# A change to a kernel

A Trainium2 kernel in raw Bass for eight cores. Each change is traced through the code before it is run; then its result is given, and at the end why.

## The inputs

From the reference program:

~~~python
D_MODEL = 1024
BATCH = 1
SEQ = 1024
DEPTH = 1
SSM_EXPAND = 2
SSM_D_INNER = SSM_EXPAND * D_MODEL
SSM_HEAD_DIM = 64
SSM_HEADS = SSM_D_INNER // SSM_HEAD_DIM
SSM_GROUPS = 8
SSM_STATE = 128
SSM_CONV = 4
SSM_CHUNK = 256
SSM_XBC = SSM_D_INNER + 2 * SSM_GROUPS * SSM_STATE
SC_WIDTH = D_MODEL
SC_CONV = 3
D_IN_PROJ = SSM_D_INNER + SSM_XBC + SSM_HEADS + 4 * SC_WIDTH
SPLIT_Z = SSM_D_INNER
SPLIT_XBC = SPLIT_Z + SSM_XBC
SPLIT_DT = SPLIT_XBC + SSM_HEADS
SPLIT_SCB = SPLIT_DT + SC_WIDTH
SPLIT_SCC = SPLIT_SCB + SC_WIDTH
SPLIT_SCX = SPLIT_SCC + SC_WIDTH
N_BRANCH = 2
DN_ALPHA = (2 * DEPTH) ** 0.25
DN_BETA = (8 * DEPTH) ** -0.25
LN_EPS = 1e-5
RMS_EPS = 1e-5
DT_MIN = 1e-3
DT_MAX = 1e-1
kernel_name = "hybrid_ssd_shortconv_gated_merge"
_drawn_inputs = setup_inputs
def setup_inputs(seed: int = 0) -> dict:
    key = jax.random.key(seed)
    ks = jax.random.split(key, 20)
    f32 = jnp.float32
    nrm = lambda k, shape, sc: jax.random.normal(k, shape, f32) * sc
    u_dt = jax.random.uniform(ks[7], (DEPTH, SSM_HEADS), f32)
    dt0 = jnp.exp(u_dt * (math.log(DT_MAX) - math.log(DT_MIN)) + math.log(DT_MIN))
    dt_bias = dt0 + jnp.log(-jnp.expm1(-dt0))
    return {
        "x": nrm(ks[0], (BATCH, SEQ, D_MODEL), 1.0),
        "c": nrm(ks[1], (BATCH, D_MODEL), 1.0),
        "w_mod": nrm(ks[2], (DEPTH, D_MODEL, 3 * D_MODEL), 0.5 * D_MODEL ** -0.5),
        "b_mod": nrm(ks[3], (DEPTH, 3 * D_MODEL), 0.01),
        "w_in": nrm(ks[4], (DEPTH, D_MODEL, D_IN_PROJ), D_MODEL ** -0.5),
        "conv_ssm_w": nrm(ks[5], (DEPTH, SSM_CONV, SSM_XBC), SSM_CONV ** -0.5),
        "conv_ssm_b": nrm(ks[6], (DEPTH, SSM_XBC), 0.01),
        "dt_bias": dt_bias,
        "a_log": jnp.log(jax.random.uniform(ks[8], (DEPTH, SSM_HEADS), f32, 1.0, 16.0)),
        "d_skip": 1.0 + nrm(ks[9], (DEPTH, SSM_HEADS), 0.1),
        "ssm_norm_w": 1.0 + nrm(ks[10], (DEPTH, SSM_D_INNER), 0.1),
        "conv_sc_w": nrm(ks[11], (DEPTH, SC_CONV, SC_WIDTH), SC_CONV ** -0.5),
        "w_branch_a": nrm(ks[12], (DEPTH, SSM_D_INNER, D_MODEL), DN_BETA * SSM_D_INNER ** -0.5),
        "w_branch_b": nrm(ks[13], (DEPTH, SC_WIDTH, D_MODEL), DN_BETA * SC_WIDTH ** -0.5),
        "w_gate": nrm(ks[14], (DEPTH, D_MODEL, N_BRANCH * D_MODEL), D_MODEL ** -0.5),
        "b_gate": nrm(ks[15], (DEPTH, N_BRANCH * D_MODEL), 0.01),
        "w_out": nrm(ks[16], (DEPTH, D_MODEL, D_MODEL), DN_BETA * D_MODEL ** -0.5),
        "ln_g": 1.0 + nrm(ks[17], (DEPTH, D_MODEL), 0.1),
        "ln_b": nrm(ks[18], (DEPTH, D_MODEL), 0.01),
    }
def setup_inputs(seed=0):
    import zlib
    import numpy as np
    out = dict(_drawn_inputs(seed))
    spreads = {}
    factors = {'b_mod': 8.0,
     'conv_ssm_b': 8.0,
     'd_skip': 8.0,
     'ssm_norm_w': 6.386,
     'b_gate': 30.065,
     'ln_b': 5.848}
    for name, (base, spread) in spreads.items():
        noise = np.random.default_rng([zlib.crc32(name.encode()), seed]).standard_normal(out[name].shape)
        drawn = base * np.exp(spread * noise) if base else spread * noise
        out[name] = __import__('jax').numpy.asarray(drawn.astype(out[name].dtype))
    for name, factor in factors.items():
        out[name] = (out[name] * factor).astype(out[name].dtype)
    return out
~~~

## The kernel

This version passes the check below. Parts that the changes do not touch are left out, as marked.

~~~python
import numpy as np
import concourse.bass as bass
from concourse import mybir
F32 = mybir.dt.float32
F32R = mybir.dt.float32r
ALU = mybir.AluOpType
ACT = mybir.ActivationFunctionType
N_CORES = 8
P = 128
SEQ = 1024
D = 1024
KT = D // P
CH = SEQ // P
OWN = SEQ - P
HALF = 512
QUARTER = 256
INNER = 2 * D
GROUPS = 8
GW = INNER // GROUPS
HEADS = 32
HPG = HEADS // GROUPS
HD = INNER // HEADS
HALO = 4
WIN = P + HALO
LN_EPS = 1e-5
RMS_EPS = 1e-5
ALPHA = 2.0 ** 0.25
X_COL = INNER
B_COL = X_COL + INNER
C_COL = B_COL + GROUPS * P
DT_COL = C_COL + GROUPS * P
SCB_COL = DT_COL + HEADS
SCC_COL = SCB_COL + D
SCX_COL = SCC_COL + D
SCG_COL = SCX_COL + D
CONV_W = 0
CONV_B = CONV_W + 4 * 32
SC_W = CONV_B + 32
B_MOD = SC_W + 3 * 8
NORM_W = B_MOD + 16
C_VEC = NORM_W + 16
MASK = C_VEC + 8
N_PAR = MASK + CH
R_DTB, R_ALOG, R_DSKIP, R_GATE = 0, HEADS, 2 * HEADS, 3 * HEADS
R_MOD = R_GATE + 2 * D
R_LNG = R_MOD + D
R_LNB = R_LNG + D
R_C = R_LNB + D
N_ROWS = R_C + D
RAW, RING = 3, 5
TAIL_RAW = 4
AHEAD = RING - 1
CV = 2
X_BY_SCALAR = 5
MOD_RING = 2
WIN_RING = 3
LO_PARTS = 2
LO_COLS = HALF // LO_PARTS
def schedule():
    own = {
        3: ([("C", 1)], [("SG", 0)]), 4: ([("SCC", 1)], [("SCX", 1)]), 5: ([], [("SB", 0)]),
        6: ([("C", 2)], [("SG", 1)]), 7: ([("SCC", 2), ("WA", 0)], [("WA", 1), ("SCX", 2)]), 8: ([], [("Z", 1)]),
        9: ([("C", 3)], [("SB", 1)]), 10: ([("SCC", 3), ("WA", 2)], [("WA", 3), ("SCX", 3)]), 11: ([], [("GT", 2)]),
        12: ([("C", 4)], []), 13: ([("SCC", 4), ("WA", 4)], [("WA", 5), ("SCX", 4)]), 14: ([], [("Z", 2)]),
        15: ([("C", 5)], []), 16: ([("SCC", 5), ("WA", 6)], [("WA", 7), ("SCX", 5)]), 17: ([], [("GT", 3)]),
        18: ([("C", 6)], [("SCC", 6)]), 19: ([("SCC", 7), ("WA", 8)], [("WA", 9), ("SCX", 6)]), 20: ([], [("Z", 3)]),
        21: ([("WA", 10), ("C", 7)], [("SCX", 7), ("WA", 11)]), 22: ([], [("GT", 1)]),
    }
    gate_mods = {5: (0,), 7: (1,), 8: (2,), 10: (3,), 11: (4,), 13: (5,), 14: (6,), 16: (7,), 17: (8,)}
    between = {16: [("qT", 0)], 19: [("gate", 0)], 22: [("qT", 1)]}
    jobs = [("first", 0), ("lo", ("P", 2, 0)), ("tap", 0), ("tap", 1),
            ("dt", 0), ("conv", 0), ("conv", 1), ("P", 2), ("dtT", 0), ("Q", 2), ("T", 0),
            ("tap", 2), ("C", 0), ("SCC", 0), ("decay", 0), ("hi", ("P", 3, 0)),
            ("conv", 2), ("Z", 0), ("T", 1), ("SCX", 0)]
    for i in range(3, 3 * GROUPS - 1):
        g, r = divmod(i, 3)
        jobs += [("P", i)] + (between.get(i, []) if r else [("A", g - 1)]) + [("Q", i), ("T", i - 1), ("tap", i)]
        jobs += own[i][0] + [("conv", i)] + own[i][1]
        jobs += [("mod", m) for m in gate_mods.get(i, ())] + [(("state", "y", "yT")[r], g - 1)]
        jobs += [("rms", g - 1)] if r == 2 else []
    i, g = 3 * GROUPS - 1, GROUPS - 1
    jobs += [("rms", g - 1), ("P", i), ("yT", g - 1), ("Q", i), ("tap", i), ("hi", ("WA", 2 * g - 1, 0)), ("conv", i),
             ("T", i - 1), ("WA", 2 * g - 2), ("GT", 0), ("T", i), ("WA", 2 * g - 1), ("A", g),
             ("state", g), ("WB", 0), ("y", g), ("WB", 1), ("yT", g), ("rms", g), ("WB", 2), ("WA", 2 * g), ("mix", 0),
             ("WB", 3), ("mT", 0), ("WA", 2 * g + 1), ("mix", 1), ("WO", 0), ("mT", 1), ("WO", 2), ("WO", 1), ("WO", 3)]
    return jobs
WINDOWS = ("C", "SCC", "SCX")
N_UNITS = {"first": 2, "P": 1, "Z": 4, "SG": 4, "SB": 4, "GT": 4,
           "WB": 2, "WA": 1, "WO": 2}
WHOLE = ("WB", "WO")
N_TFILLS = {"dt": 2, "dtT": 1, "decay": 1, "T": 2, "A": 1, "state": 1, "y": 1, "yT": 1, "qT": 1, "mT": 1, "gate": 2}
N_OFILLS = {"C": 1, "SCC": 1, "SCX": 1, "Z": 1, "SG": 1, "SB": 1, "GT": 1, "WB": 1, "WA": 1, "WO": 1}
def numbered():
    unit, tfill, ofill = {}, {}, {}
    n = t = o = 0
    for job in schedule():
        unit[job], tfill[job], ofill[job] = n, t, o
        n += N_UNITS.get(job[0], 0)
        t += N_TFILLS.get(job[0], 0)
        if job[0] in ("WB", "WO") and job[1] % 2:
            ofill[job] = ofill[(job[0], job[1] - 1)]
        else:
            o += N_OFILLS.get(job[0], 0)
    return unit, tfill, ofill, n
def tile_kind(i):
    return divmod(i, 3)
def conv_tile(i):
    g, r = tile_kind(i)
    return 16 + g if r == 0 else 2 * g + r - 1
def build(nc, x, par_in, rows_in, w_mod, w_mod_gate, w_dt, w_units, w_windows, out):
    jobs = schedule()
    unit, tfill, ofill, n_units = numbered()
    vector_units = [unit[(i[0], i[1])] + i[2] for kind, i in jobs if kind == "lo"]
    whole_units = [unit[job] + k for job in jobs if job[0] in WHOLE for k in range(N_UNITS[job[0]])]
    def lo_by_vector(n):
        return n in vector_units
    def slot_before(n):
        return max(m for m in range(n % RING, n, RING) if m not in whole_units)
    def split_count(n):
        return sum(m not in whole_units for m in range(n + 1))
    def lo_value(n):
        return sum(lo_by_vector(m) == lo_by_vector(n) and m not in whole_units for m in range(n + 1))
    top = [1152]
    def place(name, shape, dt=F32, at=None):
        size = (4 * int(np.prod(shape[1:])) + 31) // 32 * 32
        where = top[0] if at is None else at
        if at is None:
            top[0] += size
        return nc.alloc_sbuf_tensor_at(name, shape, dt, offset=where)
# ... lines 130 to 138 left out
    cv = place("cv", [P, CV, SEQ])
    bt_at = top[0]
    bt = place("bt", [P, CH - 1, P])
    xw_at = top[0]
    xw = place("xw", [P, CH, GW])
    xt_at = top[0]
    xt = place("xt", [P, CH, D])
    sz = place("sz", [P, INNER], at=xt_at)
    tg = place("tg", [P, 2 * D], at=xt_at + 8192)
    ya = place("ya", [P, D], at=xt_at + 16384)
    q = place("q", [P, D], at=xt_at + 20480)
    acc_g = place("acc_g", [P, D], at=xt_at + 24576)
    v_sc = place("v_sc", [P, KT, P], at=xt_at + 28672)
    h_f = place("h_f", [P, KT, P])
    b_scale1 = place("b_scale1", [P, KT], at=xw_at + 7488)
# ... lines 154 to 170 left out
    uf = place("uf", [P, 2, SEQ], at=cv_at)
# ... lines 172 to 177 left out
    tz = place("tz", [P, HALF])
    ident = place("ident", [P, P])
    tri = place("tri", [P, P])
    strict = place("strict", [P, P])
    strict_r = place("strict_r", [P, P], F32R)
    ones = place("ones", [P, P])
    par = place("par", [P, N_PAR])
    mhalf = place("mhalf", [P, CH])
    ms = place("ms", [P, CH])
    heads_row = place("heads_row", [P, 3 * HEADS])
    exp_a = place("exp_a", [P, HEADS], at=xw_at + 7168)
    dt_m = place("dt_m", [P, CH, HEADS])
    a_t = place("a_t", [P, CH, HEADS], at=small_at + 9 * 1024)
# ... lines 191 to 212 left out
    x_own = place("x_own", [P, D], at=u_at + 8192)
    lng_b = place("lng_b", [P, D], at=u_at + 20480)
    lnb_b = place("lnb_b", [P, D], at=u_at + 28672)
    pair = [nc.alloc_psum_tensor(f"pair{k}", [P, SEQ], F32) for k in range(2)]
    tbs = nc.alloc_psum_tensor("tbs", [P, SEQ], F32)
    tb = [tbs[:, HALF * k:HALF * (k + 1)] for k in range(2)]
    ows = nc.alloc_psum_tensor("ows", [P, SEQ], F32)
    ow = [ows[:, HALF * k:HALF * (k + 1)] for k in range(2)]
    last_columns = tb[tfill[("mT", 0)] % 2][:, 0:QUARTER]
    S = nc.alloc_semaphore
    consts = S("consts")
    par_in_s, heads_in, wdt_in = S("par_in"), S("heads_in"), S("wdt_in")
    x_in = [S(f"x_in{k}") for k in range(CH)]
    mod_in = [S(f"mod_in{k}") for k in range(MOD_RING)]
    raw_in = [S(f"raw_in{k}") for k in range(RAW + TAIL_RAW)]
    win_in, win_used = [S(f"win_in{k}") for k in range(WIN_RING)], S("windows_multiplied")
    uwin_s = S("u_window_copied")
    hi_done, lo_pool, lo_vec = S("hi_done"), S("lo_by_pool"), S("lo_by_vector")
    wdt_hi_s, wdt_lo_s = S("wdt_hi_done"), S("wdt_lo_done")
    used = S("units_multiplied")
    t_filled, t_free = S("t_filled"), [S("t_free0"), S("t_free1")]
    o_free = [S("o_free0"), S("o_free1")]
    ln_s, var_s, root_s, rstd_s = S("ln_steps"), S("variance_and_eps"), S("inverse_root"), S("rstd_ready")
    xn_act, xn_vec, xn_pool = S("x_normed_act"), S("x_normed_vec"), S("x_normed_pool")
    sc_in, c_in, c_bank_s = [[S(f"w_sc_in{k}_{a}") for a in range(2)] for k in range(KT)], S("c_row_in"), S("c_broadcast")
    mod_ready, gate_s, b1_s = S("mod_ready"), S("gate_steps"), S("scale_bias_plus_one")
    x_filled, uf_s, um_s, uhi_s = S("x_filled"), S("u_written"), S("u_masked"), S("u_hi")
    ulo_pool, ulo_vec = S("u_lo_by_pool"), S("u_lo_by_vector")
    tap_s, conv_s, silu_s = S("first_tap"), S("taps_added"), S("tile_ready")
    dt_sum_s, dts, dta, exp_a_s = S("dt_parts_added"), S("dt_steps"), S("dt_act_steps"), S("exp_a_ready")
    bo_s = S("b_own_copied")
    c_s, c_ready, v_s = S("c_taps"), S("c_ready"), S("v_steps")
    am_s = S("am_ready")
# ... lines 246 to 249 left out
    bg_in, x_own_in, late_in, last_s = S("gate_block_bias_in"), S("x_own_in"), S("late_in"), S("last_columns")
# ... lines 251 to 253 left out
    GT_ORDER = [i for kind, i in jobs if kind == "GT"]
# ... lines 255 to 257 left out
    def raw_slot(n):
        m = n - tail
        if m < 0:
            return n % RAW
        turn = m % (RAW + TAIL_RAW)
        return RAW + turn if turn < TAIL_RAW else (tail - RAW + turn - TAIL_RAW) % RAW
    def raw_loads(n):
        return sum(raw_slot(m) == raw_slot(n) for m in range(n + 1))
    def raw_unit(n):
        slot = raw_slot(n)
        if slot < RAW:
            return raw[:, slot, :].rearrange("p (j c) -> p j c", j=2)
        return raw_tail[:, 2 * (slot - RAW):2 * (slot - RAW) + 2, 0:HALF]
    def hi_unit(n):
        return w_hi[:, n % RING, :].rearrange("p (j c) -> p j c", j=2)
    def lo_unit(n):
        return w_lo[:, n % RING, :].rearrange("p (j c) -> p j c", j=2)
    def last_unit(job):
        return unit[job] + N_UNITS[job[0]] - 1
    def wait_used(eng, job):
        eng.wait_ge(used, last_unit(job) + 1)
    def wait_window(eng, job):
        eng.wait_ge(win_used, win_count(job) + 1)
    def wait_t(eng, t):
        eng.wait_ge(t_filled, t + 1)
    def wait_t_read(eng, t):
        eng.wait_ge(t_free[t % 2], t // 2 + 1)
    def wait_o_read(eng, o):
        eng.wait_ge(o_free[o % 2], o // 2 + 1)
    def wait_lo(eng, n):
        eng.wait_ge(lo_vec if lo_by_vector(n) else lo_pool, lo_value(n))
    def x_bank(kt):
        return pair[1] if kt == 1 else tbs
    def u_steps(kt, h):
        return 2 * kt + h + 1
    def wait_u_lo(eng, kt):
        eng.wait_ge(ulo_pool, min(kt + 1, KT - 1))
        eng.wait_ge(ulo_vec, kt + 1 if kt < KT - 1 else KT + 1)
    def bg_of(k):
        return bg_last if k == len(GT_ORDER) - 1 else bg_row
    def heads_of(row, g, n=HPG, h0=0):
        return row[:, HPG * g + h0:HPG * g + h0 + n]
    with nc.Block() as block:
        @block.sync
        def _(sp):
            def load_gate_mod(m):
                if m >= MOD_RING:
                    sp.wait_ge(gate_s, m - MOD_RING + 1)
                if m < KT:
                    sp.dma_start(wm[:, m % MOD_RING, :], w_mod_gate[m]).then_inc(mod_in[m % MOD_RING], 16)
                else:
                    sp.dma_start(wm[0:1, m % MOD_RING, :], rows_in[0:1, R_MOD:R_MOD + D]).then_inc(mod_in[m % MOD_RING], 16)
            def load_unit(n):
                if tail <= n < tail + TAIL_RAW:
                    wait_used(sp, ("P", 3 * GROUPS - 1))
                elif n >= RAW:
                    before = n - (RAW + TAIL_RAW if n >= tail else RAW)
                    if before in whole_units:
                        sp.wait_ge(used, before + 1)
                    else:
                        wait_lo(sp, before)
                sp.dma_start(raw_unit(n), w_units[n].rearrange("p (j c) -> p j c", j=2)).then_inc(raw_in[raw_slot(n)], 16)
            def load_x(first, end):
                for c in range(first, end):
                    sp.dma_start(xt[:, c, :], x[P * c:P * (c + 1), :]).then_inc(x_in[c], 16)
            def load_mod(kt):
                for a in range(2):
                    sp.dma_start(w_sc[:, a, kt, :], w_mod[kt, a]).then_inc(sc_in[kt][a], 16)
            load_x(0, 2)
            sp.dma_start(par[:], par_in).then_inc(par_in_s, 16)
            sp.dma_start(c_row[:], rows_in[0:1, R_C:R_C + D]).then_inc(c_in, 16)
            load_x(2, CH)
            load_unit(0)
            load_mod(0)
            load_unit(1)
            for kt in range(1, KT):
                load_mod(kt)
            sp.dma_start(wdt_raw[:], w_dt).then_inc(wdt_in, 16)
            sp.dma_start(heads_row[:], rows_in[0:1, 0:R_GATE].partition_broadcast(P).rearrange("p a d -> p (a d)")
                         ).then_inc(heads_in, 16)
            def load_window(job):
                k = win_count(job)
                if k >= WIN_RING:
                    sp.wait_ge(win_used, k - WIN_RING + 1)
                sp.dma_start(w_win[:, k % WIN_RING, :], w_windows[k]).then_inc(win_in[k % WIN_RING], 16)
            gt_loaded = [0]
            def load_gate_bias():
                k = gt_loaded[0]
                gt_loaded[0] += 1
                if k == len(GT_ORDER) - 1:
                    sp.wait_ge(gate_s, KT + 1)
                elif k:
                    wait_o_read(sp, ofill[("GT", GT_ORDER[k - 1])])
                sp.dma_start(bg_of(k)[:],
                             rows_in[0:1, R_GATE + HALF * GT_ORDER[k]:R_GATE + HALF * (GT_ORDER[k] + 1)]
                             .partition_broadcast(P).rearrange("p a d -> p (a d)")).then_inc(bg_in, 16)
# ... lines 354 to 362 left out
            for n in range(2, n_units):
                for m in mod_at.get(n, []):
                    load_gate_mod(m)
                if n in gt_at:
                    load_gate_bias()
                if n == unit[("WO", 1)]:
                    wait_o_read(sp, ofill[("GT", 0)])
                    sp.dma_start(x_own[:], x[OWN:SEQ, :]).then_inc(x_own_in, 16)
                for job in win_at.get(n, []):
                    load_window(job)
                load_unit(n)
            for dst, r0 in ((lng_b, R_LNG), (lnb_b, R_LNB)):
                sp.dma_start(dst[:], rows_in[0:1, r0:r0 + D].partition_broadcast(P).rearrange("p a d -> p (a d)")
                             ).then_inc(late_in, 16)
            for b in range(2):
                h = slice(HALF * b, HALF * (b + 1))
                sp.wait_ge(fin_s, 12 + b)
                sp.dma_start(out[:, h], ob[:, h]).then_inc(out_s, 16)
            sp.wait_ge(out_s, 32)
        @block.scalar
        def _(act):
            a_ = nc.scalar
            split = [0]
            def split_hi(upto):
                while split[0] <= min(upto, n_units - 1):
                    n = split[0]
                    split[0] += 1
                    if n in whole_units:
                        continue
                    act.wait_ge(raw_in[raw_slot(n)], 16 * raw_loads(n))
                    if n >= RING:
                        act.wait_ge(used, slot_before(n) + 1)
                    a_.copy(hi_unit(n), raw_unit(n)).then_inc(hi_done, 1)
            def normalise(c):
                act.wait_ge(rstd_s, c // (CH // 2) + 1)
                a_.activation(xt[:, c, :], xt[:, c, :], ACT.Identity, bias=shift_x[:, c:c + 1],
                              scale=rstd[:, c:c + 1]).then_inc(xn_act, 1)
            def u_fill(kt):
                act.wait_ge(x_filled, kt + 1)
                act.wait_ge(mod_ready, 2 * kt + 2)
                if kt >= 2:
                    wait_u_lo(act, kt - 2)
                    act.wait_ge(uwin_s, kt - 1)
                for h in range(2):
                    hs = slice(HALF * h, HALF * (h + 1))
                    a_.activation(uf[:, kt % 2, hs], x_bank(kt)[:, hs], ACT.Identity, bias=shift[:, kt:kt + 1],
                                  scale=scale1[:, kt:kt + 1]).then_inc(uf_s, 1)
                for h in range(2):
                    hs = slice(HALF * h, HALF * (h + 1))
                    act.wait_ge(um_s, u_steps(kt, h))
                    a_.copy(u2[:, 0, kt, hs], uf[:, kt % 2, hs]).then_inc(uhi_s, 1)
                a_.copy(u_win[:, kt, :], uf[:, kt % 2, SEQ - WIN:SEQ]).then_inc(uwin_s, 1)
            for c in range(CH // 2):
                normalise(c)
            split_hi(0)
            for c in range(CH // 2, X_BY_SCALAR):
                normalise(c)
            split_hi(1)
            for kt in range(KT):
                u_fill(kt)
                if kt == KT - 1:
                    split_hi(2)
                    act.wait_ge(wdt_in, 16)
                    a_.copy(wdt[:, :, 0:HEADS], wdt_raw[:]).then_inc(wdt_hi_s, 1)
            for job in jobs:
# ... lines 428 to 433 left out
                elif kind == "dt":
                    act.wait_ge(heads_in, 16)
                    a_.activation(exp_a[:], heads_row[:, R_ALOG:R_ALOG + HEADS], ACT.Exp).then_inc(exp_a_s, 1)
                    for k in range(2):
# ... lines 438 to 440 left out
                elif kind == "tap":
# ... lines 442 to 449 left out
                    a_.activation(cv[:, i % CV, :], pair[i % 2][:], ACT.Identity,
                                  bias=par[:, CONV_B + ct:CONV_B + ct + 1],
                                  scale=par[:, 4 * ct + 3:4 * ct + 4]).then_inc(tap_s, 1)
                    if i == 1:
                        split_hi(unit[job] + 2)
# ... lines 455 to 506 left out
                elif kind == "yT":
# ... lines 508 to 510 left out
                    for j in range(2):
                        a_.activation(y_hi[:, j, :], tb[t % 2][:, P * j:P * (j + 1)], ACT.Copy,
                                      scale=par[:, NORM_W + 2 * i + j:NORM_W + 2 * i + j + 1]).then_inc(yhi_s, 1)
                elif kind == "rms":
                    act.wait_ge(comb_s, 4 * (i + 1))
# ... lines 516 to 527 left out
        def _(pool):
            g_ = nc.gpsimd
            g_.memset(mhalf[:], -0.5).then_inc(consts, 1)
            g_.memset(ones[:], 1.0).then_inc(consts, 1)
            pool.wait_ge(consts, 2)
            g_.affine_select(out=ident[:], in_=ones[:], compare_op=ALU.is_equal, fill=0.0, base=0,
                             pattern=[[-1, P]], channel_multiplier=1).then_inc(consts, 1)
            g_.affine_select(out=tri[:], in_=ones[:], compare_op=ALU.is_ge, fill=0.0, base=0,
                             pattern=[[1, P]], channel_multiplier=-1).then_inc(consts, 1)
            g_.affine_select(out=strict[:], in_=ones[:], compare_op=ALU.is_gt, fill=0.0, base=0,
                             pattern=[[-1, P]], channel_multiplier=1).then_inc(consts, 1)
            pool.wait_ge(consts, 5)
            g_.tensor_copy(strict_r[:], strict[:]).then_inc(consts, 1)
            g_.memset(eps[:], LN_EPS).then_inc(consts, 1)
            def split_lo(n):
                pool.wait_ge(hi_done, split_count(n))
                for j in range(2):
                    for h in range(LO_PARTS):
                        cs = slice(LO_COLS * h, LO_COLS * (h + 1))
                        last = g_.tensor_tensor(lo_unit(n)[:, j, cs], raw_unit(n)[:, j, cs], hi_unit(n)[:, j, cs],
                                                ALU.subtract)
                last.then_inc(lo_pool, 1)
            roots = [0]
            def inverse_root(out, var, scale, eps, root, done):
                roots[0] += 1
                g_.tensor_scalar(ms[:, 0:root], var, scale, eps, ALU.mult, ALU.add).then_inc(var_s, 1)
                pool.wait_ge(var_s, roots[0])
                g_.tensor_tensor(out, ms[:, 0:root], mhalf[:, 0:root], ALU.pow).then_inc(done, 1)
            def x_rstd(half):
                cs = slice(CH // 2 * half, CH // 2 * (half + 1))
                pool.wait_ge(ln_s, 3 * CH // 2 * (half + 1))
                inverse_root(rstd[:, cs], mv[:, cs, 1], 1.0, LN_EPS, CH // 2, root_s)
            def y_root(g):
                pool.wait_ge(sq_s, g + 1)
                inverse_root(y_rstd[:, g:g + 1], sq[:, g:g + 1], 1.0 / GW, RMS_EPS, 1, y_rstd_s)
            pool.wait_ge(par_in_s, 16)
            x_rstd(0)
            x_rstd(1)
            pool.wait_ge(rstd_s, 2)
            g_.tensor_scalar(xt[:, CH - 1, :], xt[:, CH - 1, :], rstd[:, CH - 1:CH], shift_x[:, CH - 1:CH], ALU.mult, ALU.add
                             ).then_inc(xn_pool, 1)
            def u_mask(kt):
                for h in range(2):
                    ends = uf[:, kt % 2, HALF * h:HALF * (h + 1)].rearrange("p (c n) -> p c n", c=4)[:, :, P - HALO:P]
                    mask = par[:, MASK + 4 * h:MASK + 4 * h + 4].unsqueeze(2).broadcast_to([P, 4, HALO])
                    pool.wait_ge(uf_s, u_steps(kt, h))
                    g_.tensor_tensor(ends, ends, mask, ALU.mult).then_inc(um_s, 1)
            def u_lo(kt):
                pool.wait_ge(uhi_s, u_steps(kt, 0))
                for part in range(LO_PARTS):
                    cs = slice(LO_COLS * part, LO_COLS * (part + 1))
                    last = g_.tensor_tensor(u2[:, 1, kt, cs], uf[:, kt % 2, cs], u2[:, 0, kt, cs], ALU.subtract)
                last.then_inc(ulo_pool, 1)
            split_lo(0)
            u_mask(0)
            split_lo(1)
            for kt in range(1, KT):
                u_mask(kt)
                u_lo(kt - 1)
            pool.wait_ge(wdt_hi_s, 1)
            g_.tensor_tensor(wdt[:, :, HEADS:2 * HEADS], wdt_raw[:], wdt[:, :, 0:HEADS], ALU.subtract).then_inc(wdt_lo_s, 1)
            am_at = {unit[("P", min(3 * g + 3, 3 * GROUPS - 1))]: g for g in range(GROUPS)}
            root_at = {unit[("WA", 2 * g)]: g for g in range(GROUPS - 2)}
            root_at[last_unit(("GT", 0))] = GROUPS - 2
            root_at[last_unit(("WB", 3))] = GROUPS - 1
            for n in range(2, n_units):
# ... lines 594 to 597 left out
                if n in am_at:
                    g = am_at[n]
                    pool.wait_ge(dts, 13)
                    wait_t(pool, tfill[("decay", 0)])
                    if g:
                        wait_t(pool, tfill[("A", g - 1)])
                    for am, a_own in ((am_hi, a_hi), (am_lo, a_lo)):
                        g_.tensor_tensor(am[:], tri[:].unsqueeze(1).broadcast_to([P, HPG, P]),
# ... lines 606 to 608 left out
        def _(dve):
            v = nc.vector
            def x_rstd(half):
                cs = slice(CH // 2 * half, CH // 2 * (half + 1))
                dve.wait_ge(root_s, half + 1)
                v.scalar_tensor_tensor(out=shift_x[:, cs], in0=mv[:, cs, 0], scalar=-1.0, in1=rstd[:, cs],
                                       op0=ALU.mult, op1=ALU.mult).then_inc(rstd_s, 1)
            def x_stats(c):
                dve.wait_ge(x_in[c], 16)
                if c >= 2:
                    dve.wait_ge(ln_s, 3 * (c - 1))
                for k in range(2):
                    v.bn_stats(stats[:, c % 2, k, :], xt[:, c, HALF * k:HALF * (k + 1)]).then_inc(ln_s, 1)
                dve.wait_ge(ln_s, 3 * c + 2)
                v.bn_aggr(mv[:, c, :], stats[:, c % 2, :, :].rearrange("p a b -> p (a b)")).then_inc(ln_s, 1)
            def add_mod(kt):
                if kt == 0:
                    dve.wait_ge(c_bank_s, 1)
                    dve.wait_ge(b1_s, 1)
                for a, start, total in ((0, par[:, B_MOD + kt:B_MOD + kt + 1], shift), (1, b_scale1[:, kt:kt + 1], scale1)):
                    dve.wait_ge(sc_in[kt][a], 16)
                    v.tensor_tensor_reduce(out=w_sc[:, a, kt, :], in0=w_sc[:, a, kt, :], in1=ows[:], scale=1.0, scalar=start,
                                           op0=ALU.mult, op1=ALU.add, accum_out=total[:, kt:kt + 1]).then_inc(mod_ready, 1)
            def add_gate_mod(m):
                dve.wait_ge(mod_in[m % MOD_RING], 16 * (m // MOD_RING + 1))
                rows = wm[:, m % MOD_RING, :]
                if m:
                    dve.wait_ge(gate_s, m)
                if m == 0:
                    v.tensor_scalar(acc_g[:], rows, par[:, C_VEC:C_VEC + 1], None, ALU.mult).then_inc(gate_s, 1)
                elif m < KT:
                    v.scalar_tensor_tensor(out=acc_g[:], in0=rows, scalar=par[:, C_VEC + m:C_VEC + m + 1], in1=acc_g[:],
                                           op0=ALU.mult, op1=ALU.add).then_inc(gate_s, 1)
                else:
                    v.tensor_tensor(acc_g[0:1, :], acc_g[0:1, :], rows[0:1, :], ALU.add).then_inc(gate_s, 1)
            def split_lo(n):
                dve.wait_ge(hi_done, split_count(n))
                v.tensor_tensor(lo_unit(n), raw_unit(n), hi_unit(n), ALU.subtract).then_inc(lo_vec, 1)
            for c in range(CH // 2 + 1):
                x_stats(c)
            x_rstd(0)
            dve.wait_ge(par_in_s, 16)
            v.tensor_scalar(b_scale1[:], par[:, B_MOD + KT:B_MOD + 2 * KT], 1.0, None, ALU.add).then_inc(b1_s, 1)
            for c in range(CH // 2 + 1, CH):
                x_stats(c)
            x_rstd(1)
            dve.wait_ge(rstd_s, 2)
            for c in range(X_BY_SCALAR, CH - 1):
                v.tensor_scalar(xt[:, c, :], xt[:, c, :], rstd[:, c:c + 1], shift_x[:, c:c + 1], ALU.mult, ALU.add
                                ).then_inc(xn_vec, 1)
            def u_lo(kt, h):
                hs = slice(HALF * h, HALF * (h + 1))
                dve.wait_ge(uhi_s, u_steps(kt, h))
                v.tensor_tensor(u2[:, 1, kt, hs], uf[:, kt % 2, hs], u2[:, 0, kt, hs], ALU.subtract).then_inc(ulo_vec, 1)
            add_mod(0)
            for kt in range(1, KT):
                add_mod(kt)
                u_lo(kt - 1, 1)
            for h in range(2):
                u_lo(KT - 1, h)
            def dt_steps(t):
                step = [0]
                def done(ins):
                    step[0] += 1
                    ins.then_inc(dts, 1)
                bias = heads_row[:, 0:HEADS].unsqueeze(1).broadcast_to([P, CH, HEADS])
                parts = tb[t % 2][:].rearrange("p (c a h) -> p c a h", c=CH, a=2)
                wait_t(dve, t)
                dve.wait_ge(heads_in, 16)
                v.tensor_tensor(dtv[0][:], parts[:, :, 0, :], bias, ALU.add).then_inc(dt_sum_s, 1)
                dve.wait_ge(dt_sum_s, 1)
                v.tensor_tensor(dtv[0][:], parts[:, :, 1, :], dtv[0][:], ALU.add).then_inc(t_free[t % 2], 1)
                wait_t_read(dve, t)
                done(v.scalar_tensor_tensor(out=dtv[1][:], in0=dtv[0][:], scalar=-1.0, in1=dtv[0][:],
# ... lines 683 to 710 left out
            for job in jobs:
                kind, i = job
                t, o = tfill[job], ofill[job]
                if kind == "conv":
                    tile, c4 = cv[:, i % CV, :], 4 * conv_tile(i)
                    dve.wait_ge(tap_s, i + 1)
                    for k in range(1, 4):
                        if k > 1:
                            dve.wait_ge(conv_s, 3 * i + k - 1)
                        v.scalar_tensor_tensor(out=tile[:, k:SEQ], in0=pair[i % 2][:, 0:SEQ - k],
                                               scalar=par[:, c4 + 3 - k:c4 + 4 - k], in1=tile[:, k:SEQ],
                                               op0=ALU.mult, op1=ALU.add).then_inc(conv_s, 1)
                elif kind == "mod":
                    add_gate_mod(i)
# ... lines 725 to 908 left out
        def _(pe):
            mm = nc.tensor.matmul
            tr = nc.tensor.transpose
            def three(bank, s_hi, s_lo, m_hi, m_lo, start, stop):
                mm(bank, s_hi, m_hi, start=start, stop=False)
                mm(bank, s_hi, m_lo, start=False, stop=False)
                return mm(bank, s_lo, m_hi, start=False, stop=stop)
            def tile_part(n, i, h, ks):
                s, hs = n % RING, slice(HALF * h, HALF * (h + 1))
                for k in ks:
                    f = slice(P * k, P * (k + 1))
                    last = three(pair[i % 2][:, hs], w_hi[:, s, f], w_lo[:, s, f], u2[:, 0, k, hs], u2[:, 1, k, hs],
                                 k == 0, k == KT - 1)
                return last
            def unit_block(bank, n, j, hi, lo):
                wait_lo(pe, n)
                for k in (2 * j, 2 * j + 1):
                    s, cs = n % RING, slice(HALF * (k % 2), HALF * (k % 2 + 1))
                    last = three(bank[:], hi[:, k, :], lo[:, k, :], w_hi[:, s, cs], w_lo[:, s, cs], k == 0, k == KT - 1)
                last.then_inc(used, 1)
            def whole_block(bank, n, j, rows):
                pe.wait_ge(raw_in[raw_slot(n)], 16 * raw_loads(n))
                for k in (2 * j, 2 * j + 1):
                    last = mm(bank[:], rows[:, k, :], raw_unit(n)[:, k % 2, :], start=k == 0, stop=k == KT - 1)
                last.then_inc(used, 1)
            def t_bank(t):
                if t >= 2:
                    wait_t_read(pe, t - 2)
                return tb[t % 2]
            def o_bank(o):
                if o >= 2:
                    wait_o_read(pe, o - 2)
                return ow[o % 2]
            def x_transposes(kt):
                for c in range(CH):
                    if kt >= 2 and c % 4 == 0:
                        pe.wait_ge(uf_s, u_steps(kt - 1 if kt > 2 else 0, c // 4))
                    if kt == 0 and c % 4 == 0:
                        pe.wait_ge(xn_act, X_BY_SCALAR if c else CH // 2)
                    if kt == 0 and X_BY_SCALAR <= c < CH - 1:
                        pe.wait_ge(xn_vec, c - X_BY_SCALAR + 1)
                    if kt == 0 and c == CH - 1:
                        pe.wait_ge(xn_pool, 1)
                    last = tr(x_bank(kt)[:, P * c:P * (c + 1)], xt[:, c, P * kt:P * (kt + 1)], ident[:])
                last.then_inc(x_filled, 1)
            def first_hi(n, k, lo_of_weights):
                f = slice(P * k, P * (k + 1))
                w = (w_lo if lo_of_weights else w_hi)[:, n % RING, f]
                for h in range(2):
                    hs = slice(HALF * h, HALF * (h + 1))
                    pe.wait_ge(uhi_s, u_steps(k, h))
                    mm(pair[n][:, hs], w, u2[:, 0, k, hs], start=k == 0 and not lo_of_weights, stop=False)
            def first_lo(n, k):
                f = slice(P * k, P * (k + 1))
                for h in range(2):
                    hs = slice(HALF * h, HALF * (h + 1))
                    last = mm(pair[n][:, hs], w_hi[:, n % RING, f], u2[:, 1, k, hs], start=False, stop=k == KT - 1)
                if k == KT - 1:
                    last.then_inc(used, 1)
# ... lines 968 to 973 left out
            x_transposes(1)
            for k in range(KT):
                if 2 <= k < KT - 1:
                    x_transposes(k + 1)
                for n in range(2):
                    if k == 0 and n == 1:
                        x_transposes(2)
                        pe.wait_ge(uf_s, u_steps(1, 1))
                    pe.wait_ge(hi_done, n + 1)
                    first_hi(n, k, False)
                    if k == 0:
                        wait_lo(pe, n)
                    first_hi(n, k, True)
                if k:
                    wait_u_lo(pe, k - 1)
                    for n in range(2):
                        first_lo(n, k - 1)
            wait_u_lo(pe, KT - 1)
# ... lines 992 to 1009 left out
                    tile_part(unit[("P", i)], i, 1, range(KT)).then_inc(used, 1)
# ... lines 1011 to 1051 left out
                    def columns(cs, n0, ks, dst=None):
                        for k in ks:
                            last = mm(bank[:, cs] if dst is None else dst, m_f[:, k, :], raw_unit(n0 + (k % 4) // 2)[:, k % 2, cs], start=k == 0,
                                      stop=k == KT - 1)
                        return last
# ... lines 1057 to 1132 left out
    def stationary(w):
        return [w.reshape(KT, P, P).transpose(1, 0, 2).reshape(P, KT * P)]
    def moving(w):
        return [w[2 * P * j:2 * P * (j + 1)].reshape(2, P, HALF).transpose(1, 0, 2).reshape(P, 2 * HALF)
                for j in range(w.shape[0] // (2 * P))]
    def prefix(i):
        g, r = tile_kind(i)
        c0 = B_COL + P * g if r == 0 else X_COL + GW * g + P * (r - 1)
        return stationary(w_in[:, c0:c0 + P])
# ... lines 1142 to 1163 left out
def kernel(**inputs):
# ... lines 1165 to 1171 left out
    b_mod, w_mod = a["b_mod"][0], a["w_mod"][0]
# ... lines 1173 to 1175 left out
    rows = np.concatenate([a["dt_bias"][0], a["a_log"][0], a["d_skip"][0], a["b_gate"][0], b_mod[2 * D:],
                           a["ln_g"][0], a["ln_b"][0], a["c"][0]])[None]
    w_in = a["w_in"][0]
    w_dt = w_in[:, DT_COL:DT_COL + HEADS].reshape(KT, P, HEADS).transpose(1, 0, 2)
    units, windows = lay_out_units(w_in, a["w_gate"][0], a["w_branch_a"][0], a["w_branch_b"][0], a["w_out"][0])
    shared = {"rows": rows, "w_mod": w_sc, "w_mod_gate": w_mod[:, 2 * D:].reshape(KT, P, D), "w_dt": w_dt, "w_units": units,
              "w_windows": windows}
    in_maps = []
    for core in range(N_CORES):
        blank = P * (N_CORES - 1 - core)
        mask = np.zeros((P, CH), np.float32)
        mask[:, blank // P:] = 1.0
        par = np.concatenate([conv_w, columns(a["conv_ssm_b"][0]), sc_w, *b_sc,
                              columns(a["ssm_norm_w"][0]), columns(a["c"][0]), mask], 1)
        x_core = np.concatenate([np.zeros((blank, D), np.float32), x[0:SEQ - blank]], 0)
        in_maps.append({name: np.ascontiguousarray(value) for name, value in (shared | {"x": x_core, "par": par}).items()})
    nc = bacc.Bacc("TRN2", target_bir_lowering=False, num_devices=N_CORES, dynamic_dma_scratch_size=1024)
    given = {name: nc.dram_tensor(name, value.shape, F32, kind="ExternalInput").ap() for name, value in in_maps[0].items()}
    out = nc.dram_tensor("out", (P, D), F32, kind="ExternalOutput").ap()
    build(nc, given["x"], given["par"], given["rows"], given["w_mod"], given["w_mod_gate"], given["w_dt"], given["w_units"],
          given["w_windows"], out)
    r = run_bass_kernel_spmd(nc, in_maps, core_ids=list(range(N_CORES)))
    return np.concatenate([r.results[core]["out"] for core in range(N_CORES)], 0)[None]
~~~

## The check

Each version is built for the chip and then run in the instruction-level simulator with its race detector on. The run must end, and the outputs must be finite and agree with the reference within bounds. A version can fail by a data race, a semaphore race, a deadlock, NaN or inf, wrong values, a read of memory that it has not written, or a refusal by the build. The simulator fills memory that was never written with NaN and refuses most reads of bytes that still belong to an earlier tile.

## Change 1, to the kernel above

~~~diff
--- before.py
+++ after.py
@@ -51,7 +51,7 @@
 TAIL_RAW = 4
 AHEAD = RING - 1
 CV = 2
-X_BY_SCALAR = 5
+X_BY_SCALAR = 6
 MOD_RING = 2
 WIN_RING = 3
 LO_PARTS = 2
@@ -107,7 +107,7 @@
 def conv_tile(i):
     g, r = tile_kind(i)
     return 16 + g if r == 0 else 2 * g + r - 1
-def build(nc, x, par_in, rows_in, w_mod, w_mod_gate, w_dt, w_units, w_windows, out):
+def build(nc, x, x_par, rows_in, w_mod, w_mod_gate, w_dt, w_units, w_windows, out):
     jobs = schedule()
     unit, tfill, ofill, n_units = numbered()
     vector_units = [unit[(i[0], i[1])] + i[2] for kind, i in jobs if kind == "lo"]
@@ -142,7 +142,9 @@
     xw_at = top[0]
     xw = place("xw", [P, CH, GW])
     xt_at = top[0]
-    xt = place("xt", [P, CH, D])
+    xt_and_par = place("xt_and_par", [P, CH * D + N_PAR])
+    xt = xt_and_par[:, 0:CH * D].rearrange("p (c d) -> p c d", c=CH)
+    par = xt_and_par[:, CH * D:CH * D + N_PAR]
     sz = place("sz", [P, INNER], at=xt_at)
     tg = place("tg", [P, 2 * D], at=xt_at + 8192)
     ya = place("ya", [P, D], at=xt_at + 16384)
@@ -181,7 +183,6 @@
     strict = place("strict", [P, P])
     strict_r = place("strict_r", [P, P], F32R)
     ones = place("ones", [P, P])
-    par = place("par", [P, N_PAR])
     mhalf = place("mhalf", [P, CH])
     ms = place("ms", [P, CH])
     heads_row = place("heads_row", [P, 3 * HEADS])
@@ -221,7 +222,7 @@
     last_columns = tb[tfill[("mT", 0)] % 2][:, 0:QUARTER]
     S = nc.alloc_semaphore
     consts = S("consts")
-    par_in_s, heads_in, wdt_in = S("par_in"), S("heads_in"), S("wdt_in")
+    heads_in, wdt_in = S("heads_in"), S("wdt_in")
     x_in = [S(f"x_in{k}") for k in range(CH)]
     mod_in = [S(f"mod_in{k}") for k in range(MOD_RING)]
     raw_in = [S(f"raw_in{k}") for k in range(RAW + TAIL_RAW)]
@@ -236,7 +237,8 @@
     xn_act, xn_vec, xn_pool = S("x_normed_act"), S("x_normed_vec"), S("x_normed_pool")
     sc_in, c_in, c_bank_s = [[S(f"w_sc_in{k}_{a}") for a in range(2)] for k in range(KT)], S("c_row_in"), S("c_broadcast")
     mod_ready, gate_s, b1_s = S("mod_ready"), S("gate_steps"), S("scale_bias_plus_one")
-    x_filled, uf_s, um_s, uhi_s = S("x_filled"), S("u_written"), S("u_masked"), S("u_hi")
+    x_filled, uf_s, uhi_s = S("x_filled"), S("u_written"), S("u_hi")
+    um_vec, um_pool = S("u_masked_by_vector"), S("u_masked_by_pool")
     ulo_pool, ulo_vec = S("u_lo_by_pool"), S("u_lo_by_vector")
     tap_s, conv_s, silu_s = S("first_tap"), S("taps_added"), S("tile_ready")
     dt_sum_s, dts, dta, exp_a_s = S("dt_parts_added"), S("dt_steps"), S("dt_act_steps"), S("exp_a_ready")
@@ -320,13 +322,15 @@
             def load_x(first, end):
                 for c in range(first, end):
                     sp.dma_start(xt[:, c, :], x[P * c:P * (c + 1), :]).then_inc(x_in[c], 16)
+            def load_x_and_par():
+                sp.dma_start(xt_and_par[:, (CH - 1) * D:CH * D + N_PAR], x_par).then_inc(x_in[CH - 1], 16)
             def load_mod(kt):
                 for a in range(2):
                     sp.dma_start(w_sc[:, a, kt, :], w_mod[kt, a]).then_inc(sc_in[kt][a], 16)
-            load_x(0, 2)
-            sp.dma_start(par[:], par_in).then_inc(par_in_s, 16)
+            load_x(0, CH // 2)
             sp.dma_start(c_row[:], rows_in[0:1, R_C:R_C + D]).then_inc(c_in, 16)
-            load_x(2, CH)
+            load_x(CH // 2, CH - 1)
+            load_x_and_par()
             load_unit(0)
             load_mod(0)
             load_unit(1)
@@ -367,7 +371,7 @@
                     load_gate_bias()
                 if n == unit[("WO", 1)]:
                     wait_o_read(sp, ofill[("GT", 0)])
-                    sp.dma_start(x_own[:], x[OWN:SEQ, :]).then_inc(x_own_in, 16)
+                    sp.dma_start(x_own[:], x_par[:, 0:D]).then_inc(x_own_in, 16)
                 for job in win_at.get(n, []):
                     load_window(job)
                 load_unit(n)
@@ -409,7 +413,10 @@
                                   scale=scale1[:, kt:kt + 1]).then_inc(uf_s, 1)
                 for h in range(2):
                     hs = slice(HALF * h, HALF * (h + 1))
-                    act.wait_ge(um_s, u_steps(kt, h))
+                    if kt == 0:
+                        act.wait_ge(um_vec, h + 1)
+                    else:
+                        act.wait_ge(um_pool, u_steps(kt - 1, h))
                     a_.copy(u2[:, 0, kt, hs], uf[:, kt % 2, hs]).then_inc(uhi_s, 1)
                 a_.copy(u_win[:, kt, :], uf[:, kt % 2, SEQ - WIN:SEQ]).then_inc(uwin_s, 1)
             for c in range(CH // 2):
@@ -560,7 +567,6 @@
             def y_root(g):
                 pool.wait_ge(sq_s, g + 1)
                 inverse_root(y_rstd[:, g:g + 1], sq[:, g:g + 1], 1.0 / GW, RMS_EPS, 1, y_rstd_s)
-            pool.wait_ge(par_in_s, 16)
             x_rstd(0)
             x_rstd(1)
             pool.wait_ge(rstd_s, 2)
@@ -571,7 +577,7 @@
                     ends = uf[:, kt % 2, HALF * h:HALF * (h + 1)].rearrange("p (c n) -> p c n", c=4)[:, :, P - HALO:P]
                     mask = par[:, MASK + 4 * h:MASK + 4 * h + 4].unsqueeze(2).broadcast_to([P, 4, HALO])
                     pool.wait_ge(uf_s, u_steps(kt, h))
-                    g_.tensor_tensor(ends, ends, mask, ALU.mult).then_inc(um_s, 1)
+                    g_.tensor_tensor(ends, ends, mask, ALU.mult).then_inc(um_pool, 1)
             def u_lo(kt):
                 pool.wait_ge(uhi_s, u_steps(kt, 0))
                 for part in range(LO_PARTS):
@@ -579,7 +585,6 @@
                     last = g_.tensor_tensor(u2[:, 1, kt, cs], uf[:, kt % 2, cs], u2[:, 0, kt, cs], ALU.subtract)
                 last.then_inc(ulo_pool, 1)
             split_lo(0)
-            u_mask(0)
             split_lo(1)
             for kt in range(1, KT):
                 u_mask(kt)
@@ -647,10 +652,9 @@
             for c in range(CH // 2 + 1):
                 x_stats(c)
             x_rstd(0)
-            dve.wait_ge(par_in_s, 16)
-            v.tensor_scalar(b_scale1[:], par[:, B_MOD + KT:B_MOD + 2 * KT], 1.0, None, ALU.add).then_inc(b1_s, 1)
             for c in range(CH // 2 + 1, CH):
                 x_stats(c)
+            v.tensor_scalar(b_scale1[:], par[:, B_MOD + KT:B_MOD + 2 * KT], 1.0, None, ALU.add).then_inc(b1_s, 1)
             x_rstd(1)
             dve.wait_ge(rstd_s, 2)
             for c in range(X_BY_SCALAR, CH - 1):
@@ -660,7 +664,14 @@
                 hs = slice(HALF * h, HALF * (h + 1))
                 dve.wait_ge(uhi_s, u_steps(kt, h))
                 v.tensor_tensor(u2[:, 1, kt, hs], uf[:, kt % 2, hs], u2[:, 0, kt, hs], ALU.subtract).then_inc(ulo_vec, 1)
+            def first_mask(h):
+                ends = uf[:, 0, HALF * h:HALF * (h + 1)].rearrange("p (c n) -> p c n", c=4)[:, :, P - HALO:P]
+                mask = par[:, MASK + 4 * h:MASK + 4 * h + 4].unsqueeze(2).broadcast_to([P, 4, HALO])
+                dve.wait_ge(uf_s, u_steps(0, h))
+                v.tensor_tensor(ends, ends, mask, ALU.mult).then_inc(um_vec, 1)
             add_mod(0)
+            for h in range(2):
+                first_mask(h)
             for kt in range(1, KT):
                 add_mod(kt)
                 u_lo(kt - 1, 1)
@@ -977,11 +988,12 @@
                     x_transposes(k + 1)
                 for n in range(2):
                     if k == 0 and n == 1:
-                        x_transposes(2)
                         pe.wait_ge(uf_s, u_steps(1, 1))
                     pe.wait_ge(hi_done, n + 1)
                     first_hi(n, k, False)
                     if k == 0:
+                        if n == 0:
+                            x_transposes(2)
                         wait_lo(pe, n)
                     first_hi(n, k, True)
                 if k:
@@ -1188,11 +1200,12 @@
         par = np.concatenate([conv_w, columns(a["conv_ssm_b"][0]), sc_w, *b_sc,
                               columns(a["ssm_norm_w"][0]), columns(a["c"][0]), mask], 1)
         x_core = np.concatenate([np.zeros((blank, D), np.float32), x[0:SEQ - blank]], 0)
-        in_maps.append({name: np.ascontiguousarray(value) for name, value in (shared | {"x": x_core, "par": par}).items()})
+        own = {"x": x_core[0:OWN], "x_par": np.concatenate([x_core[OWN:SEQ], par], 1)}
+        in_maps.append({name: np.ascontiguousarray(value) for name, value in (shared | own).items()})
     nc = bacc.Bacc("TRN2", target_bir_lowering=False, num_devices=N_CORES, dynamic_dma_scratch_size=1024)
     given = {name: nc.dram_tensor(name, value.shape, F32, kind="ExternalInput").ap() for name, value in in_maps[0].items()}
     out = nc.dram_tensor("out", (P, D), F32, kind="ExternalOutput").ap()
-    build(nc, given["x"], given["par"], given["rows"], given["w_mod"], given["w_mod_gate"], given["w_dt"], given["w_units"],
+    build(nc, given["x"], given["x_par"], given["rows"], given["w_mod"], given["w_mod_gate"], given["w_dt"], given["w_units"],
           given["w_windows"], out)
     r = run_bass_kernel_spmd(nc, in_maps, core_ids=list(range(N_CORES)))
     return np.concatenate([r.results[core]["out"] for core in range(N_CORES)], 0)[None]
~~~

### Trace

1. Hunks, in the diff's order.
 - `X_BY_SCALAR` goes from 5 to 6: it alters the split of `xt` chunks between engines and the values waited on `xn_act` and `xn_vec`.
 - The `build` argument becomes `x_par`.
 - `xt` and `par` become slices of one tensor `xt_and_par`, and the separate `par` is dropped.
 - `par_in_s` is removed. `um_s` is split into `um_vec` and `um_pool`.
 - SP: `load_x` covers chunks 0 to 6, and `load_x_and_par` fills chunk 7 and `par`. `x_own` comes from `x_par[:, 0:D]`.
 - ACT: the mask wait depends on `kt`.
 - Pool: the `par_in_s` wait and `u_mask(0)` are removed.
 - DVE: `b_scale1` moves after all `x_stats`, and `first_mask` is added.
 - PE: `x_transposes(2)` moves between `first_hi(0, 0, False)` and `wait_lo(pe, 0)`.
 - Host: inputs `x` (896 rows) and `x_par`.

2. Do the chunk owners still cover 0 to 7 once each? ACT: `range(CH // 2)` gives 0..3, then `range(4, 6)` gives 4, 5. DVE: `range(6, 7)` gives 6. Pool takes 7. On PE at kt=0, c=0 waits `xn_act` 4, c=4 waits `xn_act` 6, c=6 waits `xn_vec >= 1`, and c=7 waits `xn_pool >= 1`. ACT makes exactly six increments and DVE one. Chunk 5 on ACT waits `rstd_s >= 2`, which follows `root_s` 2, which follows `ln_s` 24, so the bn_stats reads of chunk 5 are finished before it is overwritten. Every chunk has one owner and a wait of a reachable value.

3. Does the merged tensor fit the overlays? N_PAR: CONV_B 128, SC_W 160, B_MOD 184, NORM_W 200, C_VEC 216, MASK 224, total 232. 232 words are 928 bytes, which is 29 times 32. `xt_and_par` is 32768 + 928 = 33696 bytes, with no padding. The printed overlays on `xt_at` end with `v_sc` at 28672 + 4096 = 32768, exactly where `par` starts. So `sz`, `tg`, `ya`, `q`, `acc_g` and `v_sc` leave `par` intact for the later taps and norms. The total is unchanged, since the old `par` took the same 928 bytes. `h_f` moves through `top[0]`. Some placements are left out; the printed ones are anchored on named starts, and none reaches past 32768 from `xt_at`.

4. Are the new views legal operands? `xt` is `[:, 0:8192]` rearranged to p, c, d with rows contiguous; its users index `xt[:, c, ...]`. `par` is a column slice indexed as `par[:, a:b]`. Partitions still come from dim 0 with one row per step, as the Trainium skill's SBUF page requires. The float32 offset is a multiple of 4 bytes.

5. DMA shapes. Destination columns are 7168 to 8424, so 1256. The source `x_par` has 1024 + 232 = 1256 columns and 128 rows. `load_x(4, 7)` ends at row 896, which is the height of `x_core[0:OWN]`. `x_own` is [128, 1024] and reads `x_core[OWN:SEQ]`, the same rows as before. `given` takes its names from `in_maps[0]`, which has `x` and `x_par`. Each `x_in[k]` still belongs to one DMA, and 16 means all its data has landed. The two new sources agree with every printed use.

6. Who orders reads of `par` now that `par_in_s` is gone? DVE: `x_stats(7)` has `dve.wait_ge(x_in[c], 16)` and comes before `b_scale1`, so both it and `add_mod` are covered. Pool first reads `par` in `u_mask(1)`, after `pool.wait_ge(uf_s, 3)`. That increment by ACT follows `mod_ready >= 4`, and so DVE's `x_in[7]` wait. Pool has also waited `ln_s >= 24` in `x_rstd(1)`. ACT's `tap` reads `par` after `u_fill(0)`, whose `mod_ready >= 2` carries the same order. The chain closes for all three engines.

7. Does Pool lose anything else with the wait? `x_rstd(0)` waits `ln_s >= 12` for `mv`, and `mhalf` is behind `pool.wait_ge(consts, 2)`. Its chunk 7 write waits `rstd_s >= 2`. Nothing there leaned on `par_in_s`.

8. `b_scale1` moved: the single `b1_s` increment still precedes `dve.wait_ge(b1_s, 1)` in `add_mod(0)` in DVE's queue. `x_rstd(1)` waits `root_s` 2, which does not need `b1_s`. No circle arises.

9. The first mask. ACT `u_fill(0)` writes both halves of `uf` slot 0, `uf_s` = 1 and 2, then waits `um_vec >= 1`. DVE has run `add_mod(0)` (`mod_ready` = 2), waits `uf_s >= 1`, multiplies, `um_vec` = 1; then `uf_s >= 2`, `um_vec` = 2. ACT copies: `uhi_s` = 1, 2. Can ACT wait on something behind DVE? It needs `mod_ready` 2 and `x_filled` 1, whose `xn_vec` increment comes earlier on DVE. Then `add_mod(1)` and `u_lo(0, 1)` follow, the latter with `uhi_s >= 2`. No cycle.

10. Later masks. kt=1: Pool waits `uf_s` 3, 4 and makes `um_pool` 1, 2; ACT waits `u_steps(0, h)` = 1, 2. kt=4: Pool makes 7, 8; ACT waits `u_steps(3, h)` = 7, 8. kt=7: 13, 14 on both sides. Each semaphore has one incrementing engine, so no other increment can meet a wait.

11. Slot reuse: could ACT at kt=2 overwrite `uf` slot 0 under a reader? `wait_u_lo(act, 0)` needs `ulo_pool` 1 and `ulo_vec` 1, and `uwin_s >= 1` covers the window copy. DVE's masks finished before the copies that those `u_lo` reads follow. Pool's `u_lo(0)` reads half 0 after `uhi_s >= 1`, hence after DVE's mask. Ordered.

12. Pool now runs `split_lo(1)` without `u_mask(0)` in front. It waits `hi_done >= 2`, from `split_hi(1)`, which ACT issues before any `u_fill`. It reads `raw` slot 1 and `w_hi` slot 1 and writes `w_lo` slot 1, all first uses. The placement of `w_lo` is left out. PE's first read waits `lo_pool`.

13. PE move. `x_transposes(2)` writes `tbs`, last read by `u_fill(0)`. At c=0 it waits `uf_s >= 1`, at c=4 `uf_s >= 2`, so each half has been evacuated. It no longer follows `first_hi(0, 0, True)`, but those matmuls write `pair[0]`, in other banks. Does interleaving break the open group? The Trainium skill's PSUM page says `first_mm` clears bits only in the bank written, and `tbs` and `pair[0]` share none. `pair[1]`, the bank of kt=1, is still guarded by `pe.wait_ge(uf_s, u_steps(1, 1))` = 4. `x_filled` still counts kt 0, 1, 2 in order. Before it PE waits only `uhi_s` 2 and `hi_done` 1, both supplied without `x_filled` 3. Later transposes, such as kt=3 with `uf_s` 5 and 6, are unchanged.

14. The new DVE op has two SBUF inputs, both from partition 0, so the quadrant hazard of the Trainium skill's VectorE page does not arise. Broadcast mask shape [128, 4, 4] equals `ends` [128, 4, 4].

15. Weighing. No fault was found. The riskiest new access is `first_mask` writing `uf` in place between ACT's fill and its copy; `dve.wait_ge(uf_s, u_steps(0, h))` and `act.wait_ge(um_vec, h + 1)` close both sides. The remaining doubt is an unprinted placement beside `xt`. The version is expected to pass.

Verdict before the run: it passes the check (chance of passing: 91 in 100).

### Result

The version passed the check. It also gave the right result on a Trainium2 chip.

## Why change 1 passed

A near version read memory that it had not written, or went out of bounds:

~~~text
RuntimeError: Attempt to read data for sbuf tensor xt_59 (id: 16) accessed memory that's potentially conflicting with
  - xt_par_61 (line 129, 
~~~

From that version to this one:

~~~diff
--- before.py
+++ after.py
@@ -143,7 +143,7 @@
     xw = place("xw", [P, CH, GW])
     xt_at = top[0]
-    xt = place("xt", [P, CH, D])
-    par = place("par", [P, N_PAR])
-    xt_par = place("xt_par", [P, D + N_PAR], at=xt_at + 4 * (CH - 1) * D)
+    xt_and_par = place("xt_and_par", [P, CH * D + N_PAR])
+    xt = xt_and_par[:, 0:CH * D].rearrange("p (c d) -> p c d", c=CH)
+    par = xt_and_par[:, CH * D:CH * D + N_PAR]
     sz = place("sz", [P, INNER], at=xt_at)
     tg = place("tg", [P, 2 * D], at=xt_at + 8192)
@@ -324,5 +324,5 @@
                     sp.dma_start(xt[:, c, :], x[P * c:P * (c + 1), :]).then_inc(x_in[c], 16)
             def load_x_and_par():
-                sp.dma_start(xt_par[:], x_par).then_inc(x_in[CH - 1], 16)
+                sp.dma_start(xt_and_par[:, (CH - 1) * D:CH * D + N_PAR], x_par).then_inc(x_in[CH - 1], 16)
             def load_mod(kt):
                 for a in range(2):
~~~

The easiest place to break is the merged load. One DMA fills the last `xt` chunk and `par` together, while later code reads both by their own names. In this version both names are views of one allocation, `xt_and_par`, and the DMA writes `xt_and_par[:, (CH - 1) * D:CH * D + N_PAR]`, columns 7168 to 8424. The reads `xt[:, c, :]` and `par[:, ...]` therefore meet bytes written under the same tensor.

The near version used the same bytes: `xt_par` was placed at `xt_at + 4 * (CH - 1) * D`, 28672 bytes in, and is 5024 bytes long, so it ended at 33696, exactly where `par` ends. But it was a separate tensor over `xt` and `par`. Its DMA made `xt_par` the latest writer. A read through `xt` was then refused with "Attempt to read data for sbuf tensor xt_59 ... potentially conflicting with - xt_par_61". The reader is likely `v.bn_stats` on chunk 7, the first printed reader after that load; the message does not name the instruction. The rule is inferred from the message and the stated check: bytes belong to the tensor that last wrote them.

The other risk is order without `par_in_s`. `dve.wait_ge(x_in[c], 16)` for chunk 7 precedes `b_scale1` and the `mod_ready` increments that ACT waits for; Pool follows through `uf_s`.

The trace in hindsight. The forecast was right. Steps 3 and 5 come nearest the deciding point: one tensor of 33696 bytes and a DMA of 1256 columns into it. Neither says that write and read must share an allocation, which is what the near version's run shows. Step 6 closes the lost `par_in_s` wait.

Step 13 is false in "Before it PE waits only `uhi_s` 2 and `hi_done` 1": `x_transposes(0)` also waits `xn_act` 4 and 6, `xn_vec` 1 and `xn_pool` 1. All are supplied without `x_filled` 3, so its conclusion stands.

Steps 3 and 12 rest partly on left-out placements. The result settles the doubt in step 15 about a placement beside `xt`.

To carry over. When one DMA is made to fill two buffers that are read under their own names, check that both names are views of the tensor the DMA writes, not separate tensors placed over the same bytes. Then check that each reader of the second buffer is ordered behind the merged load's semaphore.
